# A change to a kernel

A Trainium2 kernel in raw Bass. Each change is traced through the code before it is run; then its result is given, and at the end why.

## The inputs

From the reference program:

~~~python
D_MODEL = 1024
BATCH = 1
SEQ = 1024
DEPTH = 1
DEC_BATCH = 1
DEC_SEQ = 512
PAST_LEN = 128
GRID_W = 64
N_BRANCH = 3
BRANCH_W = D_MODEL // 2
NA_HEAD_DIM = 64
NA_HEADS = BRANCH_W // NA_HEAD_DIM
NA_KH = 8
NA_KW = 16
NA_QC = 16
NA_KB = NA_QC + NA_KW
NA_NCB = GRID_W // NA_QC
DN_HEAD_DIM = 128
DN_HEADS = BRANCH_W // DN_HEAD_DIM
DN_CHUNK = 64
CONV_W = 4
LRU_WIDTH = BRANCH_W
LRU_BLOCKS = 8
LRU_BLOCK_W = LRU_WIDTH // LRU_BLOCKS
LRU_C = 8.0
D_FF = 4 * D_MODEL
SPLIT_SIZES = (3 * BRANCH_W, 3 * BRANCH_W, BRANCH_W, 2 * DN_HEADS, 2 * DN_HEADS, LRU_WIDTH, LRU_WIDTH, N_BRANCH * D_MODEL)
D_IN_PROJ = sum(SPLIT_SIZES)
NORM_EPS = 1e-6
kernel_name = "hybrid_na_gdn_rglru_encoder"
~~~

The reference program's inputs, by name, type and shape:

~~~text
x_prompt: float32 [1, 1024, 1024]
x_sample: float32 [1, 512, 1024]
norm1: float32 [1, 1024]
w_in: float32 [1, 1024, 7696]
na_rpb: float32 [1, 8, 15, 31]
dn_conv_w: float32 [1, 4, 1536]
dn_a_log: float32 [1, 2, 4]
dn_dt_bias: float32 [1, 2, 4]
dn_norm: float32 [1, 128]
lru_conv_w: float32 [1, 4, 512]
lru_conv_b: float32 [1, 512]
lru_w_r: float32 [1, 2, 8, 64, 64]
lru_b_r: float32 [1, 2, 512]
lru_w_i: float32 [1, 2, 8, 64, 64]
lru_b_i: float32 [1, 2, 512]
lru_lam: float32 [1, 2, 512]
w_br: float32 [1, 3, 512, 1024]
w_out: float32 [1, 1024, 1024]
norm2: float32 [1, 1024]
w_mlp1: float32 [1, 1024, 4096]
w_mlp2: float32 [1, 4096, 1024]
norm_f: float32 [1024]
~~~

## The kernel

This version passes the check below. Parts that the changes do not touch are left out, as marked.

~~~python
from contextlib import ExitStack
import concourse.bass as bass
import numpy as np
from concourse import mybir
F32 = mybir.dt.float32
F32R = mybir.dt.float32r
U8 = mybir.dt.uint8
ACT = mybir.ActivationFunctionType
ALU = mybir.AluOpType
AX = mybir.AxisListType
P = 128
D = 1024
KD = D // P
SEG = [(0, 1024), (1024, 512)]
T = 1536
NT = T // P
# ... lines 17 to 28 left out
HEADS = 4
# ... lines 30 to 81 left out
class Chain:
    def __init__(self, eng, sem, i, per):
        self.eng, self.sem, self.i, self.per, self.n = eng, sem, i, per, 0
    def add(self, ins):
        ins.then_inc(self.sem, 1)
        self.n += 1
        return ins
    def link(self, ins):
        self.add(ins)
        self.wait()
    def wait(self):
        self.eng.wait_ge(self.sem, self.i * self.per + self.n)
    def end(self):
        assert self.n == self.per, self.n
# ... lines 96 to 146 left out
def conv_steps(dve, c, out, xpad, cw, bias=None):
# ... lines 148 to 157 left out
def front(nc, sources, gain, w, proj, o_t, conv_w, conv_b, w_r, b_r, w_i, b_i, lam, u_hi, u_lo, ident, ones, rpb, v_mid, near,
          bias_t, g_rows, cols, a_log, dt_bias, dn_w, dn_y, gates_landed):
    CT = BW // P
# ... lines 161 to 194 left out
    with Space(nc, "pj") as s:
# ... lines 196 to 200 left out
        bias = s.sb("bias", [2, 2, CT])
# ... lines 202 to 215 left out
        xq, yd, th, squares, roots = (s.sb(v, shape) for v, shape in (
# ... lines 217 to 230 left out
        loaded, gate_in, param_in, stored, zeroed = (s.sem(v) for v in ("loaded", "gate_in", "param_in", "stored", "zeroed"))
# ... lines 232 to 242 left out
        gelu_sq, gelu_poly, gelu_in, gelu_th, gg_done, sum_done, out_done = (s.sem(v) for v in (
# ... lines 244 to 270 left out
        def _(sp):
# ... lines 272 to 293 left out
            def load_lru(i):
# ... lines 295 to 299 left out
                if i:
                    sp.wait_ge(out_done, i)
# ... lines 302 to 359 left out
            for d in range(2):
                sp.dma_start(bias[:, 0, d], b_r[d].rearrange("(i p) -> p i", p=P), allow_slow_non_contiguous=True).then_inc(param_in, 16)
# ... lines 362 to 370 left out
            for p in range(NSL + 1):
# ... lines 372 to 380 left out
                if c is not None:
                    i, n = DN_UNITS[c]
                    if c == 0:
                        sp.wait_ge(stored, 16 * CT)
# ... lines 385 to 409 left out
                if i is not None:
                    sp.wait_ge(out_done, i + 1)
                    sp.dma_start(o_t[2 * CT + i], m[:]).then_inc(stored, 16)
            sp.wait_ge(stored, 16 * CT)
# ... lines 414 to 422 left out
        def _(pool):
            def low_square(g):
# ... lines 425 to 428 left out
                pool.tensor_tensor(sq_lo[:, g % 2], squares[:, tb * TB:(tb + 1) * TB], sq_hi[:, g % 2].bitcast(F32),
# ... lines 430 to 444 left out
            for p in range(1, NSL):
# ... lines 446 to 462 left out
                if p == DN0 - 2:
                    pool.wait_ge(out_done, CT)
# ... lines 465 to 467 left out
        def _(act):
            def high_square(g):
                e2, tb = divmod(g, NTB)
# ... lines 471 to 473 left out
                act.copy(sq_hi[:, g % 2], squares[:, tb * TB:(tb + 1) * TB]).then_inc(dn_high, 1)
            def high_w(n):
                act.wait_ge(w_in[n % 2], n // 2 * 16 + 16)
                if n >= 2:
                    act.wait_ge(mm_done, n - 1)
                act.copy(w_hi[:, n % 2], w_raw[:, n % 2]).then_inc(hi_done, 1)
# ... lines 480 to 484 left out
            def tanh_gates(i, d, tb):
                sl = slice(tb * TB, (tb + 1) * TB)
                act.wait_ge(gates_mm, 12 * i + 6 * d + 2 * tb + 2)
                for half, r in enumerate(halves):
                    last = act.activation(sg[r, sl], psg[r, half], ACT.Tanh, bias=bias[r, 0, d, i:i + 1], scale=0.5)
                last.then_inc(r_tanh, 1)
                for half, r in enumerate(halves):
                    o = halves[half ^ 1]
                    last = act.activation(ti[r, sl], psg[o, half], ACT.Tanh, bias=bias[o, 1, d, i:i + 1], scale=0.5)
                last.then_inc(i_tanh, 1)
            def decay(i, d):
                c = d * CT + i
                act.wait_ge(r_tanh, 6 * i + 3 * d + 3)
                act.activation(a[:], sg[:], ACT.Exp, bias=nsp4[:, c:c + 1], scale=nsp4[:, c:c + 1]).then_inc(a_done, 1)
                act.wait_ge(a_done, 2 * i + d + 1)
                act.activation(sg[:], sg[:], ACT.Tanh, bias=sp4[:, c:c + 1], scale=sp4[:, c:c + 1]).then_inc(r_done, 1)
# ... lines 501 to 508 left out
            for j in range(NT):
# ... lines 510 to 514 left out
                if j in (2, 3):
                    high_w(j - 2)
            high_u(NT - 1)
            act.wait_ge(exp_ready, 1)
            act.activation(lt[:, 2], lt[:, 1], ACT.Exp, scale=-1.0).then_inc(exp_done, 1)
            act.wait_ge(params_done, 1)
            act.copy(ones_r[:], ones[:]).then_inc(ones_made, 1)
            for p in range(1, NSL + 1):
# ... lines 523 to 529 left out
                if p + 1 < NSL:
                    high_w(p + 1)
                if p == DECAY:
                    act.wait_ge(dprm_in, 32)
                    act.activation(ea[r96, :], al[r96, :], ACT.Exp).then_inc(decay_exp, 1)
# ... lines 535 to 537 left out
                    act.activation(e[r96, :], t1[r96, :], ACT.Exp, scale=-1.0).then_inc(dexp_done, 1)
                i = lru(p, 1)
                if i is not None:
                    act.wait_ge(gate_in, 16 * i + 16)
                    if i:
                        act.wait_ge(m_done, 2 * i)
                        act.wait_ge(out_done, i)
                    act.activation(ti[:], gt[:], ACT.Square).then_inc(gelu_sq, 1)
                    act.wait_ge(gelu_sq, i + 1)
                    act.activation(tg[:], ti[:], ACT.Copy, scale=0.044715, bias=1.0).then_inc(gelu_poly, 1)
# ... lines 548 to 580 left out
                if c is not None and DN_UNITS[c][1] < 2:
# ... lines 582 to 584 left out
                    for tb in range(NTB):
                        g = NTB * e2 + tb
                        act.wait_ge(dn_sum, g + 1)
                        act.activation(roots[:, tb], psg[:, g % 2], ACT.Sqrt, bias=eps[:]).then_inc(dn_root, 1)
# ... lines 589 to 591 left out
                if c is not None and DN_UNITS[c][1] < 2:
# ... lines 593 to 602 left out
                    act.activation(squares[:], yd[:, c % NYB], ACT.Square).then_inc(dn_square, 1)
# ... lines 604 to 606 left out
        def _(pe):
# ... lines 608 to 639 left out
                    pe.wait_ge(scaled, 2 * NT)
                for half, r in enumerate(halves):
                    pe.matmul(psg[:, half], wri[r, i % 2, d], xc[r, tb * TB:(tb + 1) * TB], start=True, stop=True,
                              tile_position=(64 * half, 0)).then_inc(gates_mm, 1)
            for j in range(G):
# ... lines 645 to 650 stand in the diff
                    if tb == 0:
# ... lines 652 to 658 stand in the diff
            for p in range(2, NSL):
                pe.wait_ge(lo_done, p + 1)
                evicted(pe, p - 2)
                for k in range(KD):
                    for tb in range(NTB):
# ... lines 664 to 682 left out
        def _(dve):
# ... lines 684 to 715 left out
            c = Chain(dve, chain, 0, 1 + 2 + LOG1P_STEPS + 4)
            dve.wait_ge(param_in, 16 * (1 + CT + 8))
            lmf = lm[:].rearrange("p d i -> p (d i)")
            c.add(dve.tensor_scalar(bias[:].rearrange("p g d i -> p (g d i)"), bias[:].rearrange("p g d i -> p (g d i)"), 0.5, None, ALU.mult))
            c.link(dve.tensor_scalar(lt[:, 0], lmf, -1.0, None, ALU.mult))
            c.link(dve.tensor_tensor(lt[:, 1], lt[:, 0], lmf, ALU.max))
# ... lines 722 to 724 left out
            c.link(dve.tensor_scalar(lt[:, 0], lt[:, 0], 0.0, None, ALU.max))
            c.link(dve.tensor_tensor(sp2[:], sp2[:], lt[:, 0], ALU.add))
# ... lines 727 to 730 left out
            c.end()
            def direction(i, d):
# ... lines 733 to 737 left out
                if i and d == 0:
                    dve.wait_ge(stored, 16 * i)
# ... lines 740 to 750 left out
            def decays():
                c = Chain(dve, dchain, 0, 7 + LOG1P_STEPS)
                dve.wait_ge(dprm_in, 32)
                dve.wait_ge(a_in, 16)
                c.link(dve.tensor_scalar(ar[r96, :], ar[r96, :], dt[r96, :], None, ALU.add))
                c.link(dve.scalar_tensor_tensor(t1[r96, :], ar[r96, :], -1.0, ar[r96, :], ALU.mult, ALU.max))
# ... lines 757 to 759 left out
                c.link(dve.scalar_tensor_tensor(t1[r96, :], ar[r96, :], 0.0, t1[r96, :], ALU.max, ALU.add))
                dve.wait_ge(decay_exp, 1)
                c.link(dve.tensor_scalar(t1[r96, :], t1[r96, :], ea[r96, :], -1.0, ALU.mult, ALU.mult))
# ... lines 763 to 765 left out
                c.link(dve.tensor_scalar(br[r96, :], br[r96, :], 1.0, 0.5, ALU.add, ALU.mult))
                dve.sem_inc(sums, 2)
                c.end()
            dve.wait_ge(zeroed, 3)
            for p in range(1, NSL + 1):
# ... lines 771 to 799 left out
                if i is not None:
# ... lines 801 to 803 left out
                    cc = Chain(dve, conv_chain, i, 2 * CW)
                    conv_steps(dve, cc, xc, xpad, cw[:, i], cb[:, i:i + 1])
                    dve.sem_inc(conv_done, 1)
                    cc.end()
# ... lines 808 to 824 left out
                if c is not None:
# ... lines 826 to 830 left out
                    dc = Chain(dve, dn_chain, c, 2 * CW)
                    conv_steps(dve, dc, yd[:, c % NYB], xq[:, c % 2], dcw[:, c])
                    dve.sem_inc(dn_conv, 1)
                    dc.end()
# ... lines 835 to 851 left out
                if i is not None:
# ... lines 853 to 856 left out
                    dve.scalar_tensor_tensor(m[:], m[:], 0.25, tg[:], ALU.mult, ALU.mult).then_inc(out_done, 1)
def decay_row(g_rows, h, d):
    return g_rows[bass.ds(h + d * (2 * HEADS + HEADS), 1), :].to_broadcast([P, T])
def attention(nc, proj, v_mid, bias_t, o_t, ident, masks, dn_y, g_rows, cols, ahead, oz, gates_landed, mixed_landed):
    U = NH_PAIR * NA_UNITS
    NBB = 4
    NVG = 8
    KMAX = max(na_keys(g)[1] for g in range(NR // NA_GROUP)) * NA_COLS
    LOADS = [(i, g, ty) for i in range(NH_PAIR) for g in range(NR // NA_GROUP) for ty in range(NA_TYPES)]
    def unit(u):
        i, r = divmod(u, NA_UNITS)
        g, j = divmod(r, NA_BLOCKS)
        k0, n = na_keys(g)
        return i, g, j, k0, n, n * NA_COLS
    def table(u):
        i, g, j = unit(u)[:3]
        return LOADS.index((i, g, NA_TYPE[j]))
    def group(u):
        i, k = divmod(u, NA_UNITS)
# ... lines 876 to 879 left out
    y2, gq, kb, gneg, gbeta, cx = ahead
# ... lines 881 to 883 left out
    with Space(nc, "na") as s:
# ... lines 885 to 888 left out
        stored = [s.sem(f"stored{b}") for b in range(2)]
        scored, biased, exped, recip, normed, turned, copied, mixed, out_done, v_turned, v_copied, seen = (s.sem(x) for x in (
            "scored", "biased", "exped", "recip", "normed", "turned", "copied", "mixed", "out_done", "v_turned", "v_copied",
# ... lines 892 to 897 left out
        bias = s.sb("bias", [NBB, 2, KMAX])
# ... lines 899 to 907 left out
        def _(sp):
            def load_qk(i, a):
                for buf, sems, t0, c in ((qt, q_in, 0, cut["q"]), (kt, k_in, NH_PAIR, cut["k"])):
                    sl = slice(c, T) if a else slice(0, c)
                    sp.dma_start(buf[:, i % 2, sl], proj[i + t0, :, sl]).then_inc(sems[a][i % 2], 16)
# ... lines 913 to 916 left out
            def load_bias(n):
# ... lines 918 to 923 left out
                sp.dma_start(bias[:, n % NBB, :, 0:k], src).then_inc(bias_in[n % NBB], 16)
            def store(i, g):
                sp.wait_ge(out_done, i * NA_UNITS + (g + 1) * NA_BLOCKS)
                sl = slice(g * NA_GROUP * GRID, (g + 1) * NA_GROUP * GRID)
                last = (i, g) == (NH_PAIR - 1, 2)
                sp.dma_start(o_t[i, :, sl], ot[:, i % 2, sl]).then_inc(mixed_landed if last else stored[i % 2], 16)
# ... lines 930 to 937 left out
            for u in range(U + 4):
# ... lines 939 to 944 left out
                n = next((n for n in range(NBB, len(LOADS)) if max(x for x in range(U) if table(x) == n - NBB) == u - 1), None)
# ... lines 946 to 950 left out
                i, k = divmod(u, NA_UNITS)
# ... lines 952 to 957 left out
                if u >= 4 and u % 4 == 0 and u >= 8:
                    i, g = divmod((u - 8) // 4, 3)
                    store(i, g)
            store(NH_PAIR - 1, 2)
            for b in range(2):
                sp.wait_ge(stored[b], NH_PAIR // 2 * 48 - 16 * b)
            sp.wait_ge(dy_in, 48)
        @block.gpsimd
        def _(pool):
            delta_masks(pool, mask_chain, mask_work, *masks)
            pool.wait_ge(dg_in, 32)
            for n in range(2 * NTB):
                tg, d = divmod(n, 2)
# ... lines 971 to 974 left out
        def _(pe):
# ... lines 976 to 1004 left out
            for u in range(U + 2):
# ... lines 1006 to 1008 left out
                if m >= 0:
# ... lines 1010 to 1012 left out
                    if m >= 2:
                        pe.wait_ge(out_done, m - 1)
# ... lines 1015 to 1034 left out
        def _(dve):
            dve.tensor_scalar(gbeta[:], cols[:, :, 2:4], 1e-30, None, ALU.max).then_inc(d_rates, 1)
            dve.tensor_scalar(gneg[:], cols[:, :, 0:2], -1.0, None, ALU.mult).then_inc(d_cols, 1)
            for u in range(U + 2):
                if u < U:
                    width = unit(u)[-1]
                    n = table(u)
                    dve.wait_ge(bias_in[n % NBB], n // NBB * 16 + 16)
                    dve.wait_ge(scored, u + 1)
                    for h in range(2):
# ... lines 1045 to 1047 left out
                        dve.tensor_tensor_reduce(sc[:, u % 2 * 2 + h, 0:width], ps_s[:, u % 2, h, 0:width],
                                                 bias[:, n % NBB, h, 0:width], -1.0, 1e38, ALU.add, ALU.min,
# ... lines 1050 to 1077 left out
                if m >= 0:
                    i, g, j = unit(m)[:3]
                    dve.wait_ge(mixed, m + 1)
                    if m % NA_UNITS == 0 and i >= 2:
                        dve.wait_ge(stored[i % 2], 48 * (i // 2))
                    dve.tensor_copy(ot[:, i % 2, g * NA_GROUP * GRID:(g + 1) * NA_GROUP * GRID]
                                    .rearrange("p (r c) -> p r c", c=GRID)[:, :, j * NA_QC:(j + 1) * NA_QC],
                                    ps_o[:, m % 2, 0:P].rearrange("p (r c) -> p r c", c=NA_QC)).then_inc(out_done, 1)
        @block.scalar
        def _(act):
            def delta_decay(e):
                a, j = divmod(e, 4)
                n, q = divmod(a, 2)
                tg, d = divmod(n, 2)
                t = 4 * tg + j
                act.wait_ge(d_masked, a + 1)
                act.activation(dd0[:, a, j], dd0[:, a, j], ACT.Exp, bias=(gbeta, gneg)[q][:, 0, d, t:t + 1],
# ... lines 1095 to 1098 left out
            for u in range(U + 1):
                if u < U:
                    width = unit(u)[-1]
                    for h in range(2):
# ... lines 1103 to 1105 left out
                        act.activation(pr[:, u % 2 * 2 + h, 0:width], sc[:, u % 2 * 2 + h, 0:width], ACT.Exp,
                                       bias=nmax[:, 2 * u + h:2 * u + h + 1], scale=-1.0,
# ... lines 1108 to 1124 left out
    def keep(n, tile, pattern, base, step, fill=0.0):
# ... lines 1126 to 1156 left out
U_LAG, T_LAG = 2, 4
Q32 = tuple(slice(32 * q, 32 * q + 32) for q in range(4))
LEN_COLS = 42
SQUARES_AT, LENGTHS_AT, MEAN_AT, ROOT_AT, DIAG_AT = 3, (4, 5, 6), 7, 9, 9
SPREAD_AT, NORM_AT = (10, 12, 14), (11, 13, 15)
# ... lines 1162 to 1167 stand in the diff
INCL_END = {1: 1, 3: 3, 4: 2}
AMAT_IN = {0: (4, 5), 1: (0, 1), 2: (3, 2)}
QK_IN = {0: (4, 5), 2: (0, 1), 5: (3, 2)}
CUT_IN, WIDE_IN, ZTANH_IN, ZGATE_IN, SPREAD_IN = 2, 3, 4, 6, 7
EG_IN = (5, 6)
SOLVE = 2 + 2 * 14
FIRST_BRANCH = 2
EARLY = BW // P * NTB
def early_piece(early, q):
    qk2, am = early[0:2]
    b = qk2[:, 0] if q < EARLY // 2 else am[:]
# ... lines 1179 to 1182 left out
def strided(buf, at, dims):
    a = buf[:]
    return bass.AP(tensor=a.tensor, offset=a.offset + at, ap=[a.ap[0]] + dims)
def deltanet(nc, proj, dn_y, g_rows, cols, masks, ahead, o_t, norm_w, ident, ones, oz, w_br, mixed_landed):
# ... lines 1187 to 1193 stand in the diff
                 "osum", "osq", "oss", "omean", "orr", "oroot", "odiag", "obc", "onorm", "zt", "gated", "s0", "blank", "seen", "early_in")
        S = {x: s.sem(x) for x in names}
        y2, gq, kb, gneg, gbeta, cx = ahead
        with nc.sbuf_tensor("dn_th", [P, T], F32) as th:
# ... lines 1198 to 1202 left out
        qk2 = s.sb("qk", [2, NG6, 4, P])
# ... lines 1204 to 1208 left out
        c1, c2, sol = s.sb("c1", [32, 32]), s.sb("c2", [32, 32]), s.sb("sol", [32, 32])
        part = s.sb("part", [2 * 56])
        nw = s.sb("nw", [1])
        oms, orr, ors = (s.sb(v, [NT]) for v in ("oms", "orr", "ors"))
        ps = s.ps("ps", [8, 4, P])
        early = (qk2, am, gq)
# ... lines 1215 to 1235 left out
        def done(i, step, j):
# ... lines 1237 to 1245 left out
        def by_direction(buf, rows, d):
            return buf[rows].rearrange("p (t d) j n -> p t d j n", d=2)[:, :, d]
        def compact(buf, rows, d):
            return buf[rows, d * NT:(d + 1) * NT].rearrange("p (t j) c -> p t j c", j=4)
        @block.sync
        def _(sp):
            sp.sem_inc(S["stored"], 16)
            sp.dma_start(nw[:], norm_w.rearrange("(p a) -> p a", a=1)).then_inc(S["prm_in"], 16)
# ... lines 1254 to 1259 left out
            def load_g(h):
                if h >= 2:
                    sp.wait_ge(S["o_mm"], (h - 1) * 24)
                for d in range(2):
                    sp.dma_start(gq[:, h % 2, d], decay_row(g_rows, h, d)).then_inc(S["g_in"], 16)
            def load_z(h):
                sp.dma_start(zt, flat(proj[dsl(h + TILE_Z)].rearrange("a p n -> p a n"))).then_inc(S["z_in"], 16)
            def store(i):
                sp.wait_ge(S["out_done"], i + 1)
                sp.dma_start(flat(o_t[dsl(i + HEADS)].rearrange("a p n -> p a n")), work[:]).then_inc(S["stored"], 16)
            sp.sem_inc(S["g_in"], 32)
            sp.sem_inc(S["y_in0"], 48)
# ... lines 1272 to 1279 left out
            def load_early(q):
                tb, k = divmod(q, kb)
# ... lines 1282 to 1293 left out
            sp.wait_ge(S["prm_in"], 16)
            sp.wait_ge(S["stored"], 16 * HEADS)
        @block.gpsimd
        def _(pool):
# ... lines 1298 to 1309 left out
            def solve(i):
                c = Chain(pool, S["solve"], i, SOLVE)
                both = [528, 2]
                pool.wait_ge(S["wide"], i + 1)
                if i:
                    pool.wait_ge(S["spread"], 2 * i)
                squares = [both, [32, 16], [1, 16]]
                c.link(pool.tensor_copy(strided(sol, 0, squares), strided(c2, 0, squares)))
                c.link(pool.memset(strided(sol, 0, [both, [33, 16]]), 1.0))
                for j in range(1, 15):
                    n = 15 - j
                    term = strided(part, 0, [[j * n, 2], [n, j], [1, n]])
                    right = strided(sol, j + 1, [both, [32, j], [1, n]])
                    c.link(pool.tensor_tensor(term, strided(sol, j, [both, [32, j], [0, n]]),
                                              strided(c2, 33 * j + 1, [both, [0, j], [1, n]]), ALU.mult))
                    c.link(pool.tensor_tensor(right, right, term, ALU.add))
                c.end()
# ... lines 1327 to 1333 left out
                pool.wait_ge(S["tn0_pool"], 4 * i + 4)
            for buf in (c1, sol):
                pool.memset(flat(buf[:]), 0.0).then_inc(S["cleared"], 1)
            for buf in (un, tn):
                pool.memset(buf[:].rearrange("p a j n -> p (a j n)"), 0.0).then_inc(S["cleared"], 1)
            pool.wait_ge(S["cleared"], 4)
            pool.sem_inc(S["mask_s"], NG6)
            pool.sem_inc(S["mask_i"], NG6)
            solve(0)
            place(0)
            for i in range(HEADS):
                pool.wait_ge(S["un0_late"], 4 * i + 4)
                if i:
                    pool.wait_ge(S["o_ev"], i * 24)
                    pool.tensor_tensor(oc[0], oc[0], oc[1], ALU.add).then_inc(S["osum"], 1)
                if i + 1 == HEADS:
                    decayed_queries(i)
                    continue
                pool.wait_ge(S["g_in"], (i + 1) * 32 + 32)
                if i:
                    pool.wait_ge(S["o_mm"], i * 24)
                for n in PREP:
                    masked(qk2[:, (i + 1) % 2, n], i + 1, n, incl).then_inc(S["mask_i"], 1)
# ... lines 1357 to 1360 left out
                solve(i + 1)
                place(i + 1)
        @block.scalar
        def _(act):
            def out_squares(h):
                act.wait_ge(S["osum"], h + 1)
                act.activation(th[:], oc[0], ACT.Square).then_inc(S["osq"], 1)
# ... lines 1368 to 1385 stand in the diff
                act.activation(gq[:, i % 2, d], gq[:, i % 2, d], ACT.Exp).then_inc(S["eg"], 1)
            def cut_blocks(i):
                act.wait_ge(S["am_done"], i * NG6 + NG6)
                if i:
                    act.wait_ge(S["un0_late"], i * 4)
# ... lines 1391 to 1395 left out
            def place(i):
# ... lines 1397 to 1405 left out
                for q in Q32:
                    act.copy(by_direction(tn, q, 0)[:, :, :, q], compact(c2, q, 0)).then_inc(S["tn0_act"], 1)
            def main(i, more):
# ... lines 1409 to 1413 left out
                for k in range(NS):
# ... lines 1415 to 1421 left out
                            last = act.copy(sbuf_s[k % 4][x, :, y], ps[x, k % 2, :, y])
                    last.then_inc(S["s_ev"], 1)
                    if T_LAG <= k < NTR + T_LAG:
                        turned(k - T_LAG)
                    if i and k == SQUARES_AT:
# ... lines 1427 to 1434 stand in the diff
                for step in range(STEPS):
                    for j, d, t in live_chains(step):
                        act.wait_ge(S["new_mm"], done(i, step, j))
                        act.copy(nb[:, j], ps[:, j, 1]).then_inc(S["new_ev"], 1)
                    if more and step in STRICT_MID:
                        strict_decays(i + 1, STRICT_MID[step])
                    if more and step == CUT_IN:
# ... lines 1442 to 1444 left out
                    for j, d, t in live_chains(step):
                        act.wait_ge(S["o_mm"], done(i, step, j))
# ... lines 1447 to 1449 left out
                    if more:
                        if step in STRICT_END:
                            strict_decays(i + 1, STRICT_END[step])
                        if step in INCL_END:
                            incl_decays(i + 1, INCL_END[step])
                        if step in EG_IN:
                            row_decays(i + 1, EG_IN.index(step))
                    if step == ZTANH_IN:
                        act.wait_ge(S["z_in"], i * 16 + 16)
                        act.wait_ge(S["stored"], i * 16 + 16)
                        act.activation(work[:], zt, ACT.Tanh, scale=0.5).then_inc(S["zt"], 1)
                if more:
# ... lines 1462 to 1464 left out
            act.sem_inc(S["exp_i"], NG6)
            act.wait_ge(S["columns"], 5)
            flat_cx = cx[:].rearrange("p h a t -> p (h a t)")
            act.activation(flat_cx, flat_cx, ACT.Exp).then_inc(S["cexp"], 1)
# ... lines 1469 to 1477 left out
        def _(pe):
# ... lines 1479 to 1508 left out
            def main(i, more):
# ... lines 1510 to 1566 left out
                if more:
# ... lines 1568 to 1572 left out
                for step in range(STEPS):
                    live = live_chains(step)
                    if step:
                        for j, d, t in live:
                            pe.wait_ge(S["st_ev"], kept(i, step - 1, j))
                            if step <= BOTH:
                                pe.wait_ge(S["o_ev"], done(i, step - 1, j))
# ... lines 1580 to 1585 left out
                    if more and step < 2:
                        gram(i + 1, 1 + step)
                    for j, d, t in live:
                        pe.wait_ge(S["new_ev"], done(i, step, j))
                        if not last_step(step, j):
                            pe.matmul(ps[:, j, 2], kd[:, d, t], nb[:, j], start=True, stop=True).then_inc(S["st_mm"], 1)
                        if step == BOTH:
                            pe.wait_ge(S["o_ev"], done(i, step - 1, 2 + j))
                        if step > BOTH:
                            pe.wait_ge(S["o_ev"], done(i, step - 1, j))
# ... lines 1596 to 1598 left out
                        pe.matmul(o, nb[:, j], qk2[:, i % 2, 2 * (t // 4) + d, t % 4], start=step == 0, stop=True).then_inc(S["o_mm"], 1)
            pe.wait_ge(S["ends"], 2)
            for d in range(2):
                last = pe.matmul(ps[:, 3, d, 0:HEADS * NT], work[:, d * P:(d + 1) * P], cols[:, :, d], start=True, stop=True)
            last.then_inc(S["ends"], 1)
# ... lines 1604 to 1607 left out
            main(HEADS - 1, False)
        @block.vector
        def _(dve):
            def out_mean(h):
                dve.wait_ge(S["oss"], NTB * h + NTB)
# ... lines 1613 to 1618 stand in the diff
                dve.tensor_tensor(diag, ident[:].unsqueeze(1).to_broadcast([P, NT, P]),
                                  ors[:].unsqueeze(2).to_broadcast([P, NT, P]), ALU.mult).then_inc(S["odiag"], 1)
            def out_norm(h, tb):
                dve.wait_ge(S["obc"], NTB * h + tb + 1)
                dve.scalar_tensor_tensor(three(work[:])[:, tb], three(oc[0])[:, tb], nw[:], flat(ps[:, 3]),
                                         ALU.mult, ALU.mult).then_inc(S["onorm"], 1)
            def out_gate(h):
                dve.wait_ge(S["onorm"], NTB * h + NTB)
                dve.wait_ge(S["gated"], h + 1)
                dve.scalar_tensor_tensor(work[:], work[:], 0.5, zt, ALU.mult, ALU.mult).then_inc(S["out_done"], 1)
            def columns():
                c = Chain(dve, S["columns"], 0, 5)
                c.add(dve.tensor_copy(cx[:, :, 0:2], cols[:, :, 0:2]))
                dve.wait_ge(S["ends"], 3)
                for d in range(2):
                    ends = ps[:, 3, d, 0:HEADS * NT].rearrange("p (h t) -> p h t", h=HEADS)
                    c.add(dve.tensor_tensor(cx[:, :, 2 + d], ends, cols[:, :, d], ALU.subtract))
                    c.add(dve.tensor_copy(cx[:, :, 4 + d], ends))
                c.end()
            def rates():
                dve.wait_ge(S["cexp"], 1)
                dve.scalar_tensor_tensor(cx[:, :, 0:2], cols[:, :, 2:4], -1.0, cx[:, :, 0:2], ALU.mult, ALU.mult).then_inc(S["columns"], 1)
                dve.wait_ge(S["columns"], 6)
# ... lines 1642 to 1648 left out
            def queries(i, n):
                tg = UN[n][0]
                decays = qk2[:, i % 2, n] if i else dd0[:, 2 * n + 1]
                dve.wait_ge(S["gram"], i * NTB + GRAMS.index(tg) + 1)
                dve.wait_ge(S["exp_i"], prepared(i, n))
                dve.tensor_tensor(qk2[:, i % 2, n], ps[:, 5 + 2 * (GRAMS.index(tg) % 2)], decays, ALU.mult).then_inc(S["qk_done"], 1)
# ... lines 1655 to 1662 left out
                for q in Q32:
                    dve.transpose(compact(c1, q, 1), by_direction(am, q, 1)[:, :, :, q]).then_inc(S["cut_d"], 1)
            def widen(i):
                dve.wait_ge(S["cut_a"], i * 4 + 4)
                dve.wait_ge(S["cut_d"], i * 4 + 4)
                if i:
                    dve.wait_ge(S["tn0_act"], i * 4)
                dve.transpose(c2[:], c1[:].rearrange("p m c -> p c m")).then_inc(S["wide"], 1)
            def narrow(i):
                dve.wait_ge(S["solve"], (i + 1) * SOLVE)
                dve.wait_ge(S["wide"], i + 1)
                dve.transpose(c1[:].rearrange("p m a -> p a m"), sol[:].rearrange("p b a -> p a b")).then_inc(S["spread"], 1)
                dve.transpose(c2[:].rearrange("p m b -> p b m"), sol[:]).then_inc(S["spread"], 1)
                dve.wait_ge(S["spread"], 2 * i + 2)
            def place(i):
                for t, free in ((slice(1, NTB), 4 * BOTH), (slice(0, 1), 24)):
# ... lines 1679 to 1682 left out
                    for q in Q32:
                        dve.tensor_copy(by_direction(un, q, 1)[:, t, :, q], compact(c2, q, 1)[:, t]).then_inc(S["un0_d1"], 1)
# ... lines 1685 to 1692 left out
            def prepare(i, part):
                if part == WIDE_IN:
                    widen(i)
                for n in AMAT_IN.get(part, ()):
                    scores(i, n)
                for n in QK_IN.get(part, ()):
                    queries(i, n)
                if part == SPREAD_IN:
                    narrow(i)
            def main(i, more):
# ... lines 1703 to 1726 left out
                for step in range(STEPS):
                    live = live_chains(step)
                    if step:
                        for j, d, t in live:
                            dve.wait_ge(S["ks"], read(i, step, j))
                            dve.wait_ge(S["new_mm"], done(i, step - 1, j))
                            dve.scalar_tensor_tensor(rb[:, j], ps[:, j, 0], cx[:, i, d, t:t + 1], bv[:, d, t], ALU.mult, ALU.add).then_inc(S["r"], 1)
                    if more:
# ... lines 1735 to 1738 left out
                    for j, d, t in live:
# ... lines 1740 to 1742 left out
                        dve.wait_ge(S["o_mm"], done(i, step, j))
# ... lines 1744 to 1747 left out
                    if more and step == CUT_IN:
                        cut_blocks(i + 1)
                if more:
                    place(i + 1)
            dve.wait_ge(S["prm_in"], 16)
            for d, row in ((0, P - 1), (1, 0)):
                dve.tensor_copy(work[:, d * P:(d + 1) * P], ident[:, row:row + 1].to_broadcast([P, P])).then_inc(S["ends"], 1)
            dve.memset(ps[:, 0:2], 0.0).then_inc(S["blank"], 1)
            for step in range(STEPS):
                prepare(0, step)
                if step == 0:
                    columns()
                if step == CUT_IN:
                    cut_blocks(0)
                if step == WIDE_IN:
                    rates()
# ... lines 1764 to 1796 left out
def merge_project(nc, proj, o_t, w_br, w_out, x_tm, under_x, rows, oz, norm_w, ident, ones, shared, w1, w2, gain2, gainf, early, gates_landed, mixed_landed):
    NB = 3
# ... lines 1799 to 1801 left out
    MS = NB * KD
    RND = NTB * NH
    SLOTS = MS + RND * KD
    ORDER = (FIRST_BRANCH, 0, 1)
    PIECES = KB * NTB
    with Space(nc, "mo") as s:
# ... lines 1808 to 1816 left out
        g_in = [s.sem(f"g_in{b}") for b in range(3)]
        x_in = [s.sem(f"x_in{b}") for b in range(NT)]
        (w_hi_done, w_lo_done, o_hi_done, o_first, o_lo_done, g_prod, gated, slot_done, mh_done, ml_done, out_done,
         added) = (s.sem(x) for x in ("w_hi_done", "w_lo_done", "o_hi_done", "o_first", "o_lo_done", "g_prod",
                                      "gated", "slot_done", "mh_done", "ml_done", "out_done", "added"))
# ... lines 1822 to 1824 left out
        oms, orr, ors = (s.sb(x, [NT]) for x in ("oms", "orr", "ors"))
        oc, squares, zt = oz[:, 0], oz[:, 1], oz[:, 2]
# ... lines 1827 to 1847 left out
        def piece(q):
            br, r = divmod(q, PIECES)
            tb, k = divmod(r, KB)
# ... lines 1851 to 1865 left out
        def at(sl):
            if sl < MS:
                return sl // KD, sl % KD, None
            return None, (sl - MS) % KD, (sl - MS) // KD
        def after_slot(eng, sl):
            if sl < MS or (sl - MS) % KD < KD - 1:
                eng.wait_ge(slot_done, sl + 1 - max(sl - MS, 0) // KD)
            else:
                eng.wait_ge(out_done, ((sl - MS) // KD + 1) * TPB)
        @block.sync
        def _(sp):
# ... lines 1877 to 1894 left out
            def load_gate(q):
                if q >= 3:
                    sp.wait_ge(gated, q - 2)
                sp.dma_start(gate[:, q % 3], proj[N_MIX + ORDER[q // KD] * KD + q % KD]).then_inc(g_in[q % 3], 16)
# ... lines 1899 to 1903 left out
            for sl in range(SLOTS):
                br, c, rd = at(sl)
                if sl + 2 < SLOTS:
                    load_w(sl + 2)
                if br is not None:
# ... lines 1909 to 1915 left out
                    if sl + 2 < MS:
                        load_gate(sl + 2)
                elif sl == MS:
                    sp.wait_ge(slot_done, MS)
                    for t in range(TPB):
                        sp.dma_start(x_tm[:, t], rows[t]).then_inc(x_in[t], 16)
                elif rd and sl - MS - KD < NT - TPB:
                    t = sl - MS - KD + TPB
                    sp.dma_start(x_tm[:, t], rows[t]).then_inc(x_in[t], 16)
                if (rd, c) == (1, 0):
                    for buf, v in ((first.g2, gain2), (first.gf, gainf)):
                        sp.dma_start(buf, v.rearrange("(a n) -> a n", a=1).to_broadcast([P, D])).then_inc(gain_in, 16)
                if (rd, c) == (2, 0):
                    sp.wait_ge(gated, MS)
# ... lines 1930 to 1941 left out
        def _(act):
            def high_w(sl):
                act.wait_ge(w_in[sl % 3], sl // 3 * 16 + 16)
                if sl >= 2:
                    after_slot(act, sl - 2)
                act.copy(w_hi[:, sl % 2], raw_w(sl)).then_inc(w_hi_done, 1)
# ... lines 1948 to 1955 left out
            def high_m(c):
                act.wait_ge(gated, MS - KD + c + 1)
                act.wait_ge(slot_done, 2 * KD)
                act.activation(m_hi[:, :, c], total[:, :, c], ACT.Copy, scale=0.5).then_inc(mh_done, 1)
            high_w(0)
            for q in range(PIECES):
# ... lines 1962 to 1969 stand in the diff
                if sl == 2:
                    act.wait_ge(last_recip, 1)
                    act.activation(ors[:], orr[:], ACT.Sqrt).then_inc(last_root, 1)
                if br is not None:
# ... lines 1974 to 1977 left out
                elif sl == MS:
# ... lines 1979 to 1995 left out
                if at_slot in HIGH_W1_AT:
                    m = HIGH_W1_AT[at_slot]
                    act.wait_ge(w1_in, 16 * (m // 2) + 16)
                    act.wait_ge(out_done, 4 * TPB)
                    act.copy(first.w1_hi(m), first.w1_raw[:, :, m % 2 * P:(m % 2 + 1) * P]).then_inc(w1_hi_done, 1)
        @block.gpsimd
        def _(pool):
# ... lines 2003 to 2010 left out
            for sl in range(SLOTS):
                br, c, rd = at(sl)
                if sl + 1 < SLOTS:
# ... lines 2014 to 2018 left out
        def _(pe):
            for sl in range(SLOTS):
# ... lines 2021 to 2023 left out
                if br is not None:
# ... lines 2025 to 2037 left out
                    if sl == 1:
                        pe.wait_ge(last_sq, 1)
                        for t in range(NT):
                            last = pe.matmul(ps[:, 6, t:t + 1], squares[:, t * P:(t + 1) * P], ones[:, 0:1], start=True, stop=True)
# ... lines 2042 to 2051 left out
                for t in range(TPB):
                    if c == 0:
                        if rd:
                            pe.wait_ge(added, (rd - 1) * TPB + t + 1)
                        else:
                            pe.wait_ge(gated, MS - 1)
                    m = slice(t * P, (t + 1) * P)
                    last = mm3(pe, out(t), m_hi[:, tb, c, m], m_lo[:, tb, c, m], w_hi[:, b], w_lo[:, b], c == 0, c == KD - 1)
                    if c == KD - 1:
                        last.then_inc(out_done, 1)
# ... lines 2062 to 2072 left out
        def _(dve):
            def last_head(q):
                if q == 1:
# ... lines 2076 to 2078 left out
                    dve.reciprocal(orr[:], oms[:]).then_inc(last_recip, 1)
                if q == 2:
                    dve.wait_ge(last_root, 1)
                    for tb in range(NTB):
                        last = dve.tensor_tensor(diag[:, tb].rearrange("p (t n) -> p t n", n=P),
                                                 ident[:].unsqueeze(1).to_broadcast([P, TPB, P]),
                                                 ors[:, tb * TPB:(tb + 1) * TPB].unsqueeze(2).to_broadcast([P, TPB, P]), ALU.mult)
# ... lines 2086 to 2102 left out
            for q in range(MS):
                br, c, _ = at(q)
                a, g = acc(q), gate[:, q % 3].rearrange("p (a n) -> p a n", a=NTB)
                dve.wait_ge(g_in[q % 3], q // 3 * 16 + 16)
# ... lines 2107 to 2129 left out
            for rd in range(RND):
                tb, n = divmod(rd, NH)
                for t in range(TPB):
                    dve.wait_ge(out_done, rd * TPB + t + 1)
# ... lines 2134 to 2161 left out
def mlp(nc, w1, w2, x_tm, gain2, gainf, outs, ident, views):
# ... lines 2163 to 2165 left out
    NB = NTB
    NQ = TPB * 2
    GG = NB * NG
    with Space(nc, "m") as s:
# ... lines 2170 to 2181 left out
        (squared, meaned, recip, rooted, normed, turned, v_hi_done, v_lo_done, fnormed, stored) = (
            s.sem(x) for x in ("squared", "meaned", "recip", "rooted", "normed", "turned", "v_hi_done", "v_lo_done",
                               "fnormed", "stored"))
# ... lines 2185 to 2191 left out
        def _(sp):
# ... lines 2193 to 2207 left out
            def store(bk):
                for t in range(bk * TPB, (bk + 1) * TPB):
                    sp.wait_ge(fnormed, t + 1)
                    sp.dma_start(outs[t], x_tm[:, t]).then_inc(stored, 16)
# ... lines 2212 to 2219 left out
            sp.wait_ge(stored, NT * 16)
# ... lines 2221 to 2437 left out
def trunk(nc, outs, x_prompt, x_sample, norm1, w_in, na_rpb, dn_conv_w, dn_a_log, dn_dt_bias, dn_norm, lru_conv_w,
          lru_conv_b, lru_w_r, lru_b_r, lru_w_i, lru_b_i, lru_lam, w_br, w_out, norm2, w_mlp1, w_mlp2, norm_f):
    with Space(nc, "landed") as landed, ExitStack() as whole:
# ... lines 2441 to 2461 left out
        oz = whole.enter_context(nc.sbuf_tensor("oz", [P, 3, T], F32))
        with ExitStack() as held:
# ... lines 2464 to 2466 left out
            ahead = [held.enter_context(nc.sbuf_tensor(f"dn_{name}", [P] + shape, F32)) for name, shape in (
# ... lines 2468 to 2505 left out
~~~

## The check

Each version is built for the chip and then run in the instruction-level simulator with its race detector on. The run must end, and the outputs must be finite and agree with the reference within bounds. A version can fail by a data race, a semaphore race, a deadlock, NaN or inf, wrong values, a read of memory that it has not written, or a refusal by the build. The simulator fills memory that was never written with NaN and refuses most reads of bytes that still belong to an earlier tile. The race detector takes semaphore waits and drains, with what follows from them, as order. Queue order serves between TensorE's matmuls and transposes, except in the row-tile case below; on another engine it does not order a compute instruction's write after an earlier compute instruction's read, whatever the distance. It also counts as data races, when nothing orders them, two engines on one PSUM bank and 32-partition quadrant, reads included; two matmuls from different row tiles of one tiling mode into one bank and quadrant; and two Pool instructions in which different Q7 cores both read or both write the same 16 partitions, the cores being counted from each operand's start partition. A wait on an engine's compute instruction covers its earlier compute instructions. Most reads of SBUF or PSUM bytes last written under another tensor's name are refused, padding included.

## Change 1, to the kernel above

~~~diff
--- before.py
+++ after.py
@@ -645,6 +645,7 @@
                 for half in range(2):
                     turn_half(j, half)
             turns = [(j, half) for j in range(G, NT) for half in range(2)]
+            TURN_AFTER = [divmod(x, KD) for x in (0, 1, 3, 4, 6, 7, 9, 10)]
             for tb in range(NTB):
                 low_before(pe, G * (tb + 1))
                 for n in range(2):
@@ -652,7 +653,7 @@
                         pe.wait_ge(lo_done, n + 1)
                     for k in range(KD):
                         last = project(n, k, tb)
-                        if k % 2 and turns:
+                        if (n, k) in TURN_AFTER and turns:
                             turn_half(*turns.pop(0))
                     if tb == NTB - 1:
                         last.then_inc(mm_done, 1)
@@ -1162,6 +1163,7 @@
 TURN_AT = (0, 2, 5, 8, 11, 13)
 TOKEN_AT = ((0, 1), (2, 3), (5, 6), (9, 10), (11, 12), (13, 14))
 INCL_AT = {11: 4, 13: 5, 15: 0}
+TABLE_AT = 10
 STRICT_LAST = (4, 5, 0)
 STRICT_MID = {0: 1, 1: 2}
 STRICT_END = {0: 3}
@@ -1187,7 +1189,7 @@
     strict, incl, join = masks
     UN = [(tg, d) for tg in range(NTB) for d in range(2)]
     with Space(nc, "dn") as s:
-        names = ("y_in0", "y_in1", "z_in", "g_in", "prm_in", "stored", "out_done", "ends", "columns",
+        names = ("y_in0", "y_in1", "z_in", "g_in", "prm_in", "stored", "out_done", "ends", "columns", "table",
                  "kt_mm", "kt_ev", "cexp", "eg", "qd", "gram", "mask_s", "mask_i", "exp_s", "exp_i", "am_done", "qk_done",
                  "cleared", "cut_a", "cut_d", "wide", "solve", "spread", "un0_d0", "un0_d1", "un0_late", "tn0_act", "tn0_pool",
                  "s_mm", "s_ev", "u_mm", "u_ev", "t_mm", "t_ev", "ks", "r", "new_mm", "new_ev", "o_mm", "o_ev", "st_mm", "st_ev",
@@ -1368,18 +1370,19 @@
             def out_root(h):
                 act.wait_ge(S["orr"], h + 1)
                 act.activation(ors[:], orr[:], ACT.Sqrt).then_inc(S["oroot"], 1)
-            def exponentials(i, n, buf, bias, sign, done):
+            def exponentials(i, n, buf, bias, sign, done, part=(0, 1, 2, 3)):
                 tg, d = UN[n]
-                for j in range(4):
+                for j in part:
                     t = 4 * tg + j
                     last = act.activation(buf[:, j], buf[:, j], ACT.Exp, bias=bias[:, i, d, t:t + 1], scale=sign)
-                last.then_inc(done, 1)
+                if part[-1] == 3:
+                    last.then_inc(done, 1)
             def strict_decays(i, n):
                 act.wait_ge(S["mask_s"], i * NG6 + ORDER.index(n) + 1)
                 exponentials(i, n, am[:, n], gbeta, -1.0, S["exp_s"])
-            def incl_decays(i, n):
+            def incl_decays(i, n, part=(0, 1, 2, 3)):
                 act.wait_ge(S["mask_i"], prepared(i, n))
-                exponentials(i, n, qk2[:, i % 2, n], gneg, 1.0, S["exp_i"])
+                exponentials(i, n, qk2[:, i % 2, n], gneg, 1.0, S["exp_i"], part)
             def row_decays(i, d):
                 act.wait_ge(S["mask_s"], i * NG6 + NG6)
                 act.wait_ge(S["mask_i"], i * NG6 + NG6)
@@ -1427,8 +1430,13 @@
                         out_squares(i - 1)
                     if i and k == ROOT_AT:
                         out_root(i - 1)
+                    if i and k == TABLE_AT:
+                        act.wait_ge(S["oroot"], i)
+                        act.activation(orr[:, 0:1], ors[:, 0:1], ACT.Exp).then_inc(S["table"], 1)
                     if k in INCL_AT and more:
-                        incl_decays(i + 1, INCL_AT[k])
+                        incl_decays(i + 1, INCL_AT[k], (0, 1))
+                    if k - 1 in INCL_AT and more:
+                        incl_decays(i + 1, INCL_AT[k - 1], (2, 3))
                 if more:
                     for n in STRICT_LAST:
                         strict_decays(i + 1, n)
@@ -1613,6 +1621,8 @@
                 sums = flat(ps[:, 3])[:, 0:NT * LEN_COLS].rearrange("p (t c) -> p t c", c=LEN_COLS)[:, :, 0]
                 dve.tensor_scalar(oms[:], sums, 1.0 / P, EPS, ALU.mult, ALU.add).then_inc(S["omean"], 1)
                 dve.wait_ge(S["omean"], h + 1)
+                if h:
+                    dve.wait_ge(S["table"], h)
                 dve.reciprocal(orr[:], oms[:]).then_inc(S["orr"], 1)
             def out_diag(h):
                 dve.wait_ge(S["oroot"], h + 1)
@@ -1962,8 +1972,10 @@
                 high_o(q)
             for sl in range(SLOTS):
                 br, c, rd = at(sl)
-                if sl + 1 < SLOTS:
+                if sl + 1 < SLOTS and sl != MS:
                     high_w(sl + 1)
+                if sl == MS - 1:
+                    high_w(MS + 1)
                 if sl == 0:
                     act.wait_ge(last_sum, 1)
                     act.activation(squares, oc, ACT.Square).then_inc(last_sq, 1)
~~~

### Trace

1. The hunks in order.
- a) `front`, PE: `TURN_AFTER` replaces `k % 2` in choosing where `turn_half` runs among the projections. PSUM turn buffers, same `turns` list.
- b) `TABLE_AT = 10` and a new semaphore `"table"` in `deltanet`.
- c) `exponentials` and `incl_decays` gain `part`, touching `qk2` and `exp_i`.
- d) ACT `main`: a new Exp of `ors[:, 0:1]` into `orr[:, 0:1]` at k == 10, and each inclusive decay of `INCL_AT` split over k and k+1.
- e) DVE `out_mean`: `wait_ge(S["table"], h)` before `reciprocal(orr)`.
- f) `merge_project`, ACT: `high_w(MS + 1)` moves from sl = MS to sl = MS - 1. Touches `w_hi`, `w_in`, `slot_done`, `w_hi_done`.

2. Hunk a, counting. KD = 8, so `divmod(x, 8)` gives (0,0), (0,1), (0,3), (0,4), (0,6), (0,7), (1,1), (1,2). That is 8 per tb. The old rule gave k = 1, 3, 5, 7 for n = 0 and 1, also 8. With TB = 512 and G = 4, `turns` holds (12 - 4) * 2 = 16 entries. tb = 0 consumes j = 4..7, tb = 1 consumes j = 8..11, tb = 2 none. `low_before(pe, G * (tb + 1))` therefore still follows the turns of its block.

3. Can the earlier turns lock up? Six turns now precede n = 1 at tb = 0, where four did. n = 1 waits `lo_done, 2`, which needs `high_w(1)`, issued by ACT at j = 3 ahead of the j = 4 eviction. `high_w` waits on `mm_done` only for n >= 2, so the ACT side of the evictions of j = 4..6 has no printed need of project(1, ...). Moving turns earlier gives evictions their producers sooner. The waits inside `turn_half` and the producer of the low parts are left out. The order of turns is unchanged, so its counts are too. No cycle is visible.

4. Hunk c. `INCL_AT = {11: 4, 13: 5, 15: 0}`. Trips: k = 11 runs n = 4 parts 0, 1. k = 12 runs n = 4 parts 2, 3 and increments `exp_i`. k = 13 and 14 do n = 5. k = 15 runs n = 0 parts 0, 1, and k = 16 must run parts 2, 3. Does k = 16 exist? If NS were 16, `exp_i` would miss an increment and `queries` would stop.

5. NS is defined in lines left out, but the printed code constrains it. The loop contains `if T_LAG <= k < NTR + T_LAG`. There are NG6 = 6 groups. `solve` inverts 16-wide blocks, since `both = [528, 2]` addresses two diagonal 16-blocks of a 32 x 32 block. Going 16, 32, 64, 128 takes three joins, so 3 * 6 = 18 steps fit. The last join needs no turned result for a successor, so NTR = 12 and the upper test k < 16 has a purpose only if NS exceeds 16. This is an inference. It supports k = 16, but the printed lines do not prove it.

6. With k = 16 present, the increments per head stay one per n in the same order: 4, 5, 0, then `INCL_END`. `part[-1] == 3` is true for the default tuple and for (2, 3), false for (0, 1). `last.then_inc(done, 1)` sits on the fourth Exp; a wait on it covers the earlier ones of that engine. Each j is its own slice, exponentiated once. Both halves wait for `mask_i` at `prepared(i, n)`. The consumer `queries(i + 1, n)` starts in the step loop, after every k, so the one-step delay closes no cycle.

7. Hunk d at i = 1. k = 9: `out_root(0)` waits `orr >= 1`, Sqrt writes `ors`, `oroot` = 1. k = 10: ACT waits `oroot >= 1`, so the read of `ors` follows its write. Overwriting `orr[:, 0:1]` follows both the Sqrt's read (same wait) and DVE's write (the earlier `orr` wait). DVE `out_diag` also reads `ors`, but these two reads of SBUF, one on ACT and one on DVE, do not conflict.

8. Does the next `reciprocal(orr)` race with this Exp? `out_mean(h)` with h = 1 waits `table >= 1`, met at i = 1. With h = 2 it waits for 2, met at i = 2. h = 0 precedes any Exp. The ACT increment for i = h comes in main(h), while the mean of head h is consumed in main(h + 1), so no wait points forward. The last Exp, at i = 3, has no later `reciprocal` here; the last head's statistics use other tensors in `merge_project`.

9. Is the next Sqrt's write of `ors` ordered after the Exp's read on the same engine? Queue order alone does not serve. Sqrt of head h waits `orr >= h + 1`, from the reciprocal that waited `table >= h`, which is the Exp's completion. Closed through DVE.

10. Can the throwaway Exp overflow? `ors` is 1/rms, at most about 1000 with an epsilon of 1e-6, and Exp exceeds fp32 above about 88.7, which needs an rms below about 0.011. The scale of the deltanet output is in left-out lines. An inf would land only in `orr[:, 0:1]`, whose next printed access is the overwriting `reciprocal`. It cannot reach an output; only a check of intermediates would see it. A residual risk.

11. Hunk f. MS = 3 * 8 = 24. Old calls: `high_w(25)` at sl = 24. New: sl = 23 calls 24 and 25, sl = 24 calls none, sl = 25 calls 26. Order and count are preserved, so `w_hi_done` values agree.

12. Can `high_w(25)` block? It waits on `w_in[1]` and `after_slot(act, 23)`, that is `slot_done >= 24`. SP issues `load_w(25)` at its sl = 23, before ACT's remainder of slot 23 is needed by anything printed there. ACT now waits for PE slot 23 before its own remaining slot 23 work (lines 1974-1977, left out). If that work fed PE slot 23 there would be a cycle. The PE operands for that slot are w(23), already split at sl = 22, and o pieces of the last branch. A gate activation would feed DVE's `gated`, needed only after the slot. PSUM reuse would need gates of older slots, whose ACT work came in earlier iterations. PE's `gated, MS - 1` wait belongs to slot 24, beyond `slot_done` 24.

13. Is the write of `w_hi[:, 25 % 2]` safe? It replaces slot 23's data, and the `slot_done >= 24` wait orders it after PE's read. The Pool's low split of 23 read it before PE could use it. Closed.

14. Weighing. The riskiest new access is the Exp writing `orr[:, 0:1]`; `dve.wait_ge(S["table"], h)` closes it, and transitively the `ors` reuse. Residual doubts are NS above 16, the hidden ACT lines at slot 23, and an intermediate inf. The printed structure speaks against the first two. The forecast is a pass.

Verdict before the run: it passes the check (chance of passing: 77 in 100).

### Result

The version produced NaN or inf.

~~~text
NonfiniteError: dt.float32@dn_ors_set:[[12, 128], [1, 1]]_acted has 3 nonfinite elements, 2.34375%
~~~

## Trying a fix

Step 10 found it: the Exp at `TABLE_AT` overflows. `dn_ors`, row 12 = NT, and `[1, 1]` name its input `ors[:, 0:1]`; 3 of 128 partitions make 2.34375%. The check refuses the intermediate itself. A negative scale bounds every result by 1.

~~~diff
--- before.py
+++ after.py
@@ -1433,5 +1433,5 @@
                     if i and k == TABLE_AT:
                         act.wait_ge(S["oroot"], i)
-                        act.activation(orr[:, 0:1], ors[:, 0:1], ACT.Exp).then_inc(S["table"], 1)
+                        act.activation(orr[:, 0:1], ors[:, 0:1], ACT.Exp, scale=-1.0).then_inc(S["table"], 1)
                     if k in INCL_AT and more:
                         incl_decays(i + 1, INCL_AT[k], (0, 1))
~~~

`ors` is a positive finite root, at most about 1000, so Exp of its negative lies between 0 and 1, and underflow gives a finite 0. The `table` increment, the waits and the operands stay as they were, so no new ordering or space risk arises. What remains is a fault the early stop hid: the unprinted NS, on which the split at k = 16 rests, or the moved `high_w(MS + 1)`. Chance of passing: 88 in 100.

The patched version passed the check.

The run confirms that the negative scale keeps this Exp finite. The patched version was not run on a chip. The patch removes the overflow, adds no order and gives up no part of the change. The result it changes is one that no printed line uses, so by the printed lines the outputs stay the same and the patch only quiets the check. The Exp still runs at k = 10, with its operands, its wait and the `table` increment. Deleting it with `TABLE_AT` and the `out_mean` wait would also remove the overflow, but would drop that part; this was not run. No run tested the other hunks alone.

## Why change 1 failed

The deciding rule comes from the message: an `activation`'s result must be finite even where nobody uses it. Before the change, the printed lines took Sqrt of the reciprocals and used `ors` in `out_diag` as a factor; no printed line put `ors` through Exp. `EPS` kept the root itself finite.

On a chip the code confines the inf to `orr[:, 0:1]`, which the next head's `reciprocal` overwrites in full before Sqrt reads it. After the last Exp no printed line reads it. So only the checker objects. A chip run was not made.

The trace in hindsight. Step 10 held the answer and dropped it: "It cannot reach an output; only a check of intermediates would see it." The check as stated lists NaN or inf among the failures without limiting them to outputs, so a check of intermediates had to be reckoned with. Nothing in the Exp line bounded its input: it had no scale or clamp. Step 14 then ranked this below ordering risks already closed, and its forecast of a pass was wrong.

Step 5 is weak as well: the three joins times six and NTR = 12 are guesses. The patched version keeps the split of `INCL_AT[15]` and ran to its end. That speaks for k = 16, since a missing `exp_i` increment would most likely have stopped `queries` of the next head, though `prepared` and some call sites are not printed. The semaphore steps 7 to 9 recount correctly: `table` at least h orders both `orr` and `ors`.

To carry over. This check rejects a non-finite `activation` result even if it is dead. For each `activation` that a change adds, bound the operands so that the result is finite, whoever uses it; for an fp32 Exp that means keeping the input, after scale and bias, below about 88.7.
